# Two-layer block mixing gated recurrence, retention heads and matrix-memory heads

A Trainium2 kernel in raw Bass, and a series of changes to it. Each change is traced through the code, then its result is given.

The kernel runs two layers over a 1024-token sequence plus eight single-step samples; in each layer four retention heads and then four ml heads follow a gated linear recurrence. For every head the tensor, scalar and vector engines each run a `chunks` function of ten slots, in which eight 128-token chunks pass through scores, state update, normalisation and gating while the eight sample states stream through `cst`. The sync engine loads and stores states and operands, and Pool prepares the weight tiles that the gate groups multiply into PSUM banks 0 to 2. All ordering between engines is by counting semaphores, most opened with a credit of CR = 8, and every scalar and vector operation made through the helpers is followed by a drain.

## The inputs

The reference program's inputs, by name, type and shape:

~~~text
x_prompt: float32 [1, 1024, 1024]
x_sample: float32 [8, 1, 1024]
c_prompt: float32 [1, 1024]
c_sample: float32 [8, 1024]
state_rg_h: float32 [2, 8, 1024]
state_rg_conv: float32 [2, 8, 3, 1024]
state_ml_C: float32 [2, 8, 4, 256, 256]
state_ml_n: float32 [2, 8, 4, 256]
state_ml_m: float32 [2, 8, 4]
state_ml_conv: float32 [2, 8, 3, 1024]
state_ret_S: float32 [2, 8, 4, 256, 256]
w_ada: float32 [2, 1024, 3072]
b_ada: float32 [2, 3072]
norm_pre: float32 [2, 1024]
norm_post: float32 [2, 1024]
w_in: float32 [2, 1024, 11264]
rg_conv_w: float32 [2, 4, 1024]
rg_conv_b: float32 [2, 1024]
rg_w_a: float32 [2, 8, 128, 128]
rg_b_a: float32 [2, 1024]
rg_w_x: float32 [2, 8, 128, 128]
rg_b_x: float32 [2, 1024]
rg_lambda: float32 [2, 1024]
ml_conv_w: float32 [2, 4, 1024]
ml_conv_b: float32 [2, 1024]
ml_w_q: float32 [2, 4, 256, 256]
ml_w_k: float32 [2, 4, 256, 256]
ml_w_v: float32 [2, 4, 256, 256]
ml_w_if: float32 [2, 3072, 8]
ml_b_if: float32 [2, 8]
ml_skip: float32 [2, 1024]
ml_gn: float32 [2, 1024]
ret_gn: float32 [2, 1024]
w_out: float32 [2, 1024, 1024]
~~~

## The kernel

This version passes the check below. Parts that the changes do not touch are left out, as marked.

~~~python
from contextlib import ExitStack
import numpy as np
import concourse.bass as bass
from concourse import mybir
F32 = mybir.dt.float32
F32R = mybir.dt.float32r
ACT = mybir.ActivationFunctionType
ALU = mybir.AluOpType
P = 128
DEPTH, D, SEQ, NB = 2, 1024, 1024, 8
T = SEQ + NB
KT = D // P
NG, GW = 3, T // 3
HEADS, DH, CONV = 4, 256, 4
CH, NC = 128, SEQ // 128
EPS = 1e-6
RG_C = 8.0
PAST = 8192
NADA, NIN, NOUT = 3 * KT, 11 * KT, KT
NT = NIN + NOUT
XML0, RG0, RET0, ML0, OUT0 = 0, 8, 32, 72, 88
HCOL = 36
LOG1P_TERMS = [1.0 / n for n in (15, 13, 11, 9, 7, 5, 3)]
PAR = {}
# ... lines 25 to 30 left out
NPAR = _o
CR, CD = 8, 64
DMA_CREDIT = ("xsp0", "xsp1", "cs_st0", "cs_st1", "st_out")
N_PROJ = 3 * (NIN + NOUT)
def weight_order():
    xrg, zrg, xml, zml, q, k, v, g, ga, gb, gc = (range(8 * i, 8 * i + 8) for i in range(11))
    order = list(xml)
    for j in range(8):
        order += [xrg[j], zrg[j], ga[j]]
    for h in range(4):
        a, b = 2 * h, 2 * h + 1
        order += [q[a], q[b], k[a], k[b], v[a], v[b], g[a], gc[a], g[b], gc[b]]
    for h in range(4):
        a, b = 2 * h, 2 * h + 1
        order += [zml[a], gb[a], zml[b], gb[b]]
    return order
def build(nc, io):
    with ExitStack() as ctx:
        def sb(name, shape, dt=F32):
            return ctx.enter_context(nc.sbuf_tensor(name, shape, dt))
        def sem(name):
            return ctx.enter_context(nc.semaphore(name))
# ... lines 53 to 97 left out
        W_SIZE = 15720
        work = sb("work", [P, W_SIZE])
        def wv(off, n):
            assert off + n <= W_SIZE
            return work[:, off:off + n]
        wada = [wv(o, KT * P) for o in (0, T, 7 * T, 8 * T, 9 * T)] + [wraw[0][:, :]]
        NWA = len(wada)
# ... lines 105 to 139 left out
        psum = ctx.enter_context(nc.psum_tensor("psum", [P, 8, 512], F32))
        TK, ST, PN1, PN2, PS = 3, 4, 5, 6, 7
        own = {
            "pe": "mm ada_mm sq_used ab_mm gp_done tr_mm bc_mm rg_mm kv_mm st_mm num_mm ps_mm ht_mm qk_mm dm_mm vs_mm "
                  "vb_mm hs_mm red_mm osq_used",
            "act": "evac ada_out sqr rs_sqrt uH_ready wif_ready ab_out sig_done rows_in row_exp lam_exp "
                   "tr_out exr_exp bc_out rg_sig rg_ev rg_sq2 rg_sqrt kv_out in_done qk_ev vs_out "
                   "dm_exp cs_dec sq_done red_sqrt osq ors_sqrt",
            "dve": "ada_ready rs_var tmp_ready plane_ready zeroed xj_pad conv_done xc_ready row_abs lam_abs "
                   "stk_ready rg_xc rg_fac rg_y rope_done stt vw_done sd_done h_ready var_ready hn_ready ht_done "
                   "fold_zero g_mul xc_used br_done selh dm_arg dm_done dg_done cs_new red_in red_out ors_var xnew ldone",
            "pool": "hi_done split",
            "sp": "xsp0 xsp1 cs_st0 cs_st1 st_out sdone",
        }
        S = {n: sem(n) for names in own.values() for n in names.split()}
        for n in "settled ada_in0 ada_in1 ada_in2 ada_in3 ada_in4 ada_in5 const_in x_in par_in wraw0 wraw1 wt_in0 wt_in1 rgw_in0 rgw_in1 rope_in xc_in ml_in cs_in0 cs_in1 xt_in0 xt_in1 spill out_st".split():
            S[n] = sem(n)
        def open_balance(eng, who):
            for n in own[who].split():
                eng.sem_inc(S[n], CD if n in DMA_CREDIT else CR)
        def settle(eng):
            eng.sem_inc(S["settled"], 1)
        def pcol(name, i, n=1):
            return par[:, bass.ds(PAR[name][0] + i, n)]
        def tok(ap, g):
            return ap[:, g * GW:(g + 1) * GW]
        def gate_bank(n):
            return n if n < 3 else n % 2
        def evs(l, t, g):
            return l * N_PROJ + 3 * t + g + 1
        def mms(l, t, g):
            return (l * NT + t) * 3 + g + 1
        block = ctx.enter_context(nc.Block())
        def load_state(sp, n8, b):
            sp.wait_ge(S[f"cs_st{b % 2}"], CD + 64 * n8 + 16 * (b // 2))
            settle(sp)
            sp.wait_ge(S["hs_mm"], CR + 8 * n8 + b - 1)
            settle(sp)
            sp.dma_start(cst[b % 2][:, :, :], io["st_in"][n8, :, b]).then_inc(S[f"cs_in{b % 2}"], 16)
        @block.sync
        def _(sp):
# ... lines 181 to 188 left out
            with sp.Fori(0, DEPTH) as l:
# ... lines 190 to 205 left out
                with sp.Fori(0, KT // 2) as i:
                    for s in range(2):
# ... lines 208 to 210 left out
                        sp.wait_ge(S["xc_ready"], CR + KT * l + j + 1)
                        sp.dma_start(io["xc_d"][j], yj[s]).then_inc(S[f"xsp{s}"], 16)
                with sp.Fori(0, KT // 2) as i:
                    for s in range(2):
                        j = 2 * i + s
                        sp.wait_ge(S["rg_mm"], CR + 3 * (KT * l + j - 1))
                        sp.dma_start(rgw[s].rearrange("p m j -> p (m j)"), io["rgw"][l, j]).then_inc(S[f"rgw_in{s}"], 16)
                sp.wait_ge(S["rg_y"], CR + KT * l + KT)
                settle(sp)
                sp.dma_start(io["p_m"][l], mc[:, NC:NC + 1]).then_inc(S["out_st"], 16)
# ... lines 221 to 226 left out
                for ml in (False, True):
                    with sp.Fori(0, HEADS) as h:
                        n8 = 8 * l + 4 * ml + h
                        for b in range(2):
                            load_state(sp, n8, b)
                        if ml:
                            sp.wait_ge(S["xc_used"], CR + n8)
                            sp.wait_ge(S["xsp0"], CD + 128 * (l + 1))
                            sp.wait_ge(S["xsp1"], CD + 128 * (l + 1))
                            settle(sp)
                            sp.dma_start(wqk.rearrange("p m i j -> p (m i j)"), io["wqk"][l, h]).then_inc(S["xc_in"], 16)
                            for a in range(2):
                                sp.dma_start(xc2[:, a, :], io["xc_d"][2 * h + a]).then_inc(S["xc_in"], 16)
                            sp.dma_start(wvv.rearrange("p i e -> p (i e)"), io["wv"][l, h]).then_inc(S["ml_in"], 16)
                            sp.wait_ge(S["br_done"], CR + n8)
                            settle(sp)
                            for a in range(2):
                                sp.dma_start(vt[:, a, :], io["xml_d"][2 * h + a]).then_inc(S["ml_in"], 16)
                        for b in range(NB):
                            sp.wait_ge(S["cs_new"], CR + 8 * n8 + b + 1)
                            settle(sp)
                            sp.dma_start(io["s_st"][n8, :, b], cst[b % 2][:, :, :]).then_inc(S[f"cs_st{b % 2}"], 16)
                            if b + 2 < NB:
                                load_state(sp, n8, b + 2)
                        sp.wait_ge(S["stt"], CR + 9 * n8 + 9)
                        settle(sp)
                        sp.dma_start(io["p_st"][n8], st[:, :, 0:256]).then_inc(S["st_out"], 16)
# ... lines 254 to 301 left out
        def _(pe):
            open_balance(pe, "pe")
            def proj_group(l, t, s, g, hi=uH, lo=uL, bank=None, lag=3):
                if g == 0:
                    pe.wait_ge(S["split"], CR + l * NT + t + 1)
                pe.wait_ge(S["evac"], CR + evs(l, t, g) - lag)
                for k in range(KT):
                    for n, (w, x) in enumerate(((wH, hi), (wL, hi), (wH, lo))):
                        mm = pe.matmul(psum[:, g if bank is None else bank, 0:GW], w[s][:, k, :], x[:, k, g * GW:(g + 1) * GW],
                                       start=(k == 0 and n == 0), stop=(k == KT - 1 and n == 2))
                mm.then_inc(S["mm"], 1)
            def proj(l, t, s, lag=3):
                for g in range(NG):
                    proj_group(l, t, s, g, lag=lag)
            def proj_rising(l, t, first):
                pe.wait_ge(S["split"], CR + l * NT + t + 1)
                pe.wait_ge(S["evac"], CR + evs(l, t, 0) - 1)
                for k in range(KT):
                    pe.wait_ge(S["plane_ready"], CR + first + k + 1)
                    for g in range(NG):
                        for n, (w, x) in enumerate(((wH, uH), (wL, uH), (wH, uL))):
                            mm = pe.matmul(psum[:, g, 0:GW], w[0][:, k, :], x[:, k, g * GW:(g + 1) * GW],
                                           start=(k == 0 and n == 0), stop=(k == KT - 1 and n == 2))
                        if k == KT - 1:
                            mm.then_inc(S["mm"], 1)
            def gate_group(l, t0, n):
                proj_group(l, t0 + n // 3, (n // 3) % 2, n % 3, bank=gate_bank(n), lag=3 if n == 2 else 2)
# ... lines 329 to 331 left out
            with pe.Fori(0, DEPTH) as l:
# ... lines 333 to 361 left out
                def gate_sums(n, s):
                    pe.wait_ge(S["xc_ready"], CR + n + 1)
                    for g in range(NG):
                        pe.matmul(psum[0:HCOL, ST + g, 0:GW], fj[s][:, 0, :], tok(yj[s], g), start=False, stop=False,
                                  skip_group_check=True)
                        mm = pe.matmul(psum[0:HCOL, ST + g, 0:GW], fj[s][:, 1, :], xj[s][:, 3 + g * GW:3 + (g + 1) * GW],
                                       start=False, stop=True, skip_group_check=True)
                    mm.then_inc(S["gp_done"], 1)
# ... lines 370 to 409 left out
                def stage_a(n8, c, ml):
                    cs = slice(c * CH, (c + 1) * CH)
                    pe.wait_ge(S["kv_out"], CR + 8 * n8 + c)
                    for a in range(2):
                        pe.transpose(psum[:, TK, a * P:(a + 1) * P], kt[:, a, cs], ident[:, :])
                    for a in range(2):
                        if ml:
                            mm = pe.matmul(psum[:, TK, 256:512], vt[:, a, cs], wvv[:, a, :], start=(a == 0), stop=(a == 1))
                        else:
                            mm = pe.transpose(psum[:, TK, 256 + a * P:256 + (a + 1) * P], vt[:, a, cs], ident[:, :])
                    mm.then_inc(S["kv_mm"], 1)
                    pe.wait_ge(S["sd_done"], CR + 8 * n8 + c)
                    pe.wait_ge(S["ht_done"], CR + 8 * n8 + c - 2)
                    for a in range(2):
                        mm = pe.matmul(psum[:, ST, 0:CH], kt[:, a, cs], qt[:, a, cs], start=(a == 0), stop=(a == 1))
                    mm.then_inc(S["st_mm"], 1)
                def stage_b(n8, c, ml):
                    cs, e = slice(c * CH, (c + 1) * CH), 257 if ml else 256
                    pe.wait_ge(S["vw_done"], CR + 8 * n8 + c + 1)
                    pe.wait_ge(S["sd_done"], CR + 8 * n8 + c + 1)
                    pe.wait_ge(S["h_ready"], CR + 8 * n8 + c)
                    pe.wait_ge(S["in_done"], CR + 8 * n8 + c)
                    pe.wait_ge(S["stt"], CR + 9 * n8 + c + 1)
                    pe.matmul(psum[:, PN1, 0:e], sd[c % 2], vtok[c % 2][:, 0:e], start=True, stop=True)
                    if ml:
                        for a in range(2):
                            pe.matmul(psum[:, PN1, 300 + a:301 + a], ktok[c % 2][:, a * P:(a + 1) * P], vw[c % 2][:, 256:257],
                                      start=True, stop=True)
                    for a in range(2):
                        mm = pe.matmul(psum[:, PN2, 0:e], qt[:, a, cs], st[:, a, 0:e], start=(a == 0), stop=(a == 1))
                    mm.then_inc(S["num_mm"], 1)
                    for a in range(2):
                        mm = pe.matmul(psum[:, PS, 256 * a:256 * a + 256], ktok[c % 2][:, a * P:(a + 1) * P],
                                       vw[c % 2][:, 0:256], start=True, stop=True)
                    mm.then_inc(S["ps_mm"], 1)
                def stage_c(n8, c):
                    pe.wait_ge(S["hn_ready"], CR + 8 * n8 + c + 1)
                    pe.wait_ge(S["sd_done"], CR + 8 * n8 + min(c + 3, NC))
                    pe.wait_ge(S["ht_done"], CR + 8 * n8 + c)
                    for a in range(2):
                        mm = pe.transpose(psum[:, ST, (a + 1) * P:(a + 2) * P], hn[:, a * P:(a + 1) * P], ident[:, :])
                    mm.then_inc(S["ht_mm"], 1)
                def sample_rows(n8, b):
                    pe.wait_ge(S["dg_done"], CR + 8 * n8 + b + 1)
                    pe.matmul(psum[:, 2, 0:DH], ones[:, :], dg[:, :], start=True, stop=True).then_inc(S["vb_mm"], 1)
                def sample_query(n8, b):
                    pe.wait_ge(S["cs_new"], CR + 8 * n8 + b + 1)
                    for a in range(2):
                        o = 256 + a * NB + b
                        for d in range(2):
                            mm = pe.matmul(psum[:, 2, o:o + 1], cst[b % 2][:, d, a * P:(a + 1) * P], qs[:, 0, d, b:b + 1],
                                           start=(d == 0), stop=(d == 1))
                    mm.then_inc(S["hs_mm"], 1)
                def sample_sum(n8, r):
                    pe.wait_ge(S["red_in"], CR + 2 * n8 + 1 + r)
                    for d in range(2):
                        mm = pe.matmul(psum[:, TK, 16 * r:16 * r + 8], ones[:, :], sm2[:, 1 + r, 8 * d:8 * d + 8],
                                       start=(d == 0), stop=(d == 1))
                    mm.then_inc(S["red_mm"], 1)
                def chunks(l, h, n8, t0, ml):
                    for slot in range(NC + 2):
                        if slot < NC:
                            stage_a(n8, slot, ml)
                        if slot < NC:
                            gate_group(l, t0, slot + 3)
                        if slot >= 2:
                            stage_c(n8, slot - 2)
                        if 1 <= slot <= NC:
                            stage_b(n8, slot - 1, ml)
                            sample_query(n8, slot - 1)
                        if slot == 0 and ml:
                            pe.wait_ge(S["dg_done"], CR + 8 * n8 + 1)
                            for d in range(2):
                                mm = pe.matmul(psum[:, 2, 300:308], ones[:, :], sm2[:, 6, 8 * d:8 * d + 8],
                                               start=(d == 0), stop=(d == 1))
                        if slot < NC:
                            sample_rows(n8, slot)
                        if slot >= NC:
                            if slot == NC:
                                gate_group(l, t0, slot + 3)
                                pe.wait_ge(S["kv_out"], CR + 8 * n8 + NC)
                            sample_sum(n8, slot - NC)
                settle(pe)
                with pe.Fori(0, HEADS) as h:
# ... lines 494 to 497 left out
                    for n in range(3):
                        gate_group(l, t0 + 6, n)
                    pe.wait_ge(S["rope_done"], CR + n8 + 1)
                    pe.wait_ge(S["evac"], CR + evs(l, t0 + 5, 2))
                    chunks(l, h, n8, t0 + 6, False)
                settle(pe)
                with pe.Fori(0, HEADS) as h:
                    n8 = 8 * l + 4 + h
                    t0 = ML0 + 4 * h
                    for n in range(2):
                        gate_group(l, t0, n)
                    pe.wait_ge(S["selh"], CR + 5 * l + h + 1)
                    pe.wait_ge(S["ht_done"], CR + 8 * n8)
                    for a in range(2):
                        mm = pe.matmul(psum[:, PN2 + a, 0:512], selh[:, :], nmrow[:, 512 * a:512 * a + 512], start=True, stop=True)
                    mm.then_inc(S["dm_mm"], 1)
                    pe.wait_ge(S["xc_in"], 48 * (4 * l + h) + 48)
                    pe.wait_ge(S["red_out"], CR + n8)
                    for n in range(12):
                        m, a, g = n // 6, (n // 3) % 2, n % 3
                        pe.wait_ge(S["qk_ev"], CR + 12 * (4 * l + h) + n - 2)
                        for i in range(2):
                            mm = pe.matmul(psum[:, TK + n % 3, 0:GW], wqk[:, m, i, a * P:(a + 1) * P],
                                           xc2[:, i, g * GW:(g + 1) * GW], start=(i == 0), stop=(i == 1))
                        mm.then_inc(S["qk_mm"], 1)
                    pe.wait_ge(S["ml_in"], 48 * (4 * l + h) + 48)
                    pe.wait_ge(S["dm_arg"], CR + 4 * l + h + 1)
                    for a in range(2):
                        for i in range(2):
                            mm = pe.matmul(psum[:, PS, a * NB:(a + 1) * NB], wvv[:, i, a * P:(a + 1) * P], vt[:, i, SEQ:T],
                                           start=(i == 0), stop=(i == 1))
                    mm.then_inc(S["vs_mm"], 1)
                    gate_group(l, t0, 2)
                    pe.wait_ge(S["qk_ev"], CR + 12 * (4 * l + h) + 12)
                    pe.wait_ge(S["rope_done"], CR + n8 + 1)
                    pe.wait_ge(S["vs_out"], CR + 4 * l + h + 1)
                    chunks(l, h, n8, t0, True)
                for g in range(NG):
                    if g == 0:
                        pe.wait_ge(S["br_done"], CR + 8 * l + 8)
                    pe.matmul(psum[:, ST + g, 0:GW], zf[:, 0:1].to_broadcast([P, P]), ones[:, 0:1].to_broadcast([P, GW]),
                              start=True, stop=False, skip_group_check=True)
# ... lines 540 to 551 left out
        def _(act):
            open_balance(act, "act")
            def activate(*args, **kw):
                made = act.activation(*args, **kw)
                act.drain()
                return made
            def evacuate(l, t, dst, func=ACT.Copy, scale=1.0, groups=(0, 1, 2)):
                for g in groups:
                    act.wait_ge(S["mm"], CR + mms(l, t, g))
                    activate(dst[:, g * GW:(g + 1) * GW], psum[:, g, 0:GW], func, scale=scale).then_inc(S["evac"], 1)
            act.wait_ge(S["const_in"], 96)
            with act.Fori(0, DEPTH) as l:
# ... lines 564 to 609 left out
                with act.Fori(0, KT // 2) as i:
                    for s in range(2):
# ... lines 612 to 628 left out
                        activate(rg["r"], rg["a"], ACT.Square).then_inc(S["rg_sq2"], 1)
                        act.wait_ge(S["rg_fac"], CR + n + 1)
                        activate(rg["t"], rg["r"], ACT.Sqrt, scale=1.0).then_inc(S["rg_sqrt"], 1)
                for a in range(2):
                    act.wait_ge(S["tr_mm"], CR + 2 * l + a + 1)
                    src = psum[:, TK, 0:512].rearrange("p (c q x) -> p c q x", c=4, q=4)
                    activate(ucol[:, 4 * a:4 * a + 4, 0, :], src[:, :, 0, 0:4], ACT.Copy)
                    activate(ucol[:, 4 * a:4 * a + 4, 1:4, :], src[:, :, 1:4, 0:4], ACT.Exp).then_inc(S["tr_out"], 1)
                act.wait_ge(S["stk_ready"], CR + l + 1)
                activate(exr[:, :, :], exr[:, :, :], ACT.Exp).then_inc(S["exr_exp"], 1)
                act.wait_ge(S["bc_mm"], CR + l + 1)
                activate(bc[:, :, :, :].rearrange("p h a b -> p (h a b)"), psum[:, PN1, 0:128], ACT.Copy).then_inc(S["bc_out"], 1)
                def gate_out(l, n8, t0, n):
                    q, cs = n // 3, slice((n % 3) * GW, (n % 3 + 1) * GW)
                    if n == 0:
                        act.wait_ge(S["br_done"], CR + n8)
                    if n >= 3:
                        act.wait_ge(S["g_mul"], CR + 12 * n8 + n - 2)
                    act.wait_ge(S["mm"], CR + mms(l, t0 + q, n % 3))
                    if q % 2 == 0:
                        activate(tg[q // 2][:, cs], psum[:, gate_bank(n), 0:GW], ACT.Copy)
                    activate(tg[2][:, cs], psum[:, gate_bank(n), 0:GW], ACT.Sigmoid).then_inc(S["evac"], 1)
                def chunks(l, h, n8, t0, ml):
                    e = 257 if ml else 256
                    for slot in range(NC + 2):
                        if slot < NC:
                            b = slot
                            act.wait_ge(S["kv_mm"], CR + 8 * n8 + slot + 1)
                            act.wait_ge(S["ps_mm"], CR + 8 * n8 + slot - 1)
                            activate(ktok[slot % 2], psum[:, TK, 0:256], ACT.Copy)
                            activate(vtok[slot % 2][:, 0:256], psum[:, TK, 256:512], ACT.Copy).then_inc(S["kv_out"], 1)
                        if slot >= 2:
                            act.wait_ge(S["var_ready"], CR + 8 * n8 + slot - 1)
                            activate(sm[:, 13:14], sm[:, 12:13], ACT.Sqrt).then_inc(S["sq_done"], 1)
                        if slot < NC:
                            act.wait_ge(S[f"cs_in{b % 2}"], 64 * n8 + 16 * (b // 2) + 16)
                            settle(act)
                            sc = bc[:, bass.ds(h, 1), 1, b] if ml else rcol[:, bass.ds(12 + h, 1)]
                            activate(cst[b % 2][:, :, :], cst[b % 2][:, :, :], ACT.Copy, scale=sc).then_inc(S["cs_dec"], 1)
                        if slot <= NC:
                            gate_out(l, n8, t0, slot + 3)
                        if 1 <= slot <= NC:
                            c = slot - 1
                            act.wait_ge(S["num_mm"], CR + 8 * n8 + c + 1)
                            act.wait_ge(S["h_ready"], CR + 8 * n8 + c)
                            sc = ucol[:, c, 1, bass.ds(h, 1)] if ml else rcol[:, bass.ds(h, 1)]
                            settle(act)
                            activate(inter[:, 0:e], psum[:, PN2, 0:e], ACT.Copy, scale=sc).then_inc(S["in_done"], 1)
                    act.wait_ge(S["red_out"], CR + n8 + 1)
                    activate(sm2[:, 3, 8:16], sm2[:, 3, 0:8], ACT.Sqrt).then_inc(S["red_sqrt"], 1)
                with act.Fori(0, HEADS) as h:
                    n8 = 8 * l + h
                    t0 = RET0 + 10 * h
                    act.wait_ge(S["ps_mm"], CR + 8 * n8)
                    act.wait_ge(S["rg_y"], CR + KT * (l + 1))
                    for a in range(2):
                        evacuate(l, t0 + a, qt[:, a, :])
                    for a in range(2):
                        evacuate(l, t0 + 2 + a, kt[:, a, :], scale=DH ** -0.5)
                    act.wait_ge(S["br_done"], CR + n8)
                    for a in range(2):
                        evacuate(l, t0 + 4 + a, vt[:, a, :])
# ... lines 691 to 694 left out
                with act.Fori(0, HEADS) as h:
# ... lines 696 to 714 left out
                    chunks(l, h, n8, t0, True)
                act.wait_ge(S["br_done"], CR + 8 * l + 8)
                for k in range(KT):
                    activate(uH[:, k, :], xm[:, k, :], ACT.Copy).then_inc(S["uH_ready"], 1)
                act.wait_ge(S["plane_ready"], CR + 2 * KT * (l + 1))
                with act.Fori(0, KT // 2) as i:
                    for s in range(2):
                        j = 2 * i + s
                        n = KT * l + j
                        for g in range(NG):
                            act.wait_ge(S["mm"], CR + mms(l, OUT0 + j, g))
                            settle(act)
                            activate(xm[:, bass.ds(j, 1), g * GW:(g + 1) * GW], psum[:, g, 0:GW].unsqueeze(1), ACT.Copy).then_inc(S["evac"], 1)
                        act.wait_ge(S["osq_used"], CR + n - 1)
                        settle(act)
                        activate(sq[s].unsqueeze(1), xm[:, bass.ds(j, 1), :], ACT.Square).then_inc(S["osq"], 1)
                act.wait_ge(S["ors_var"], CR + l + 1)
                activate(rs, rs, ACT.Sqrt).then_inc(S["ors_sqrt"], 1)
        @block.vector
        def _(dve):
            open_balance(dve, "dve")
            def fenced(op):
                def run(*args, **kw):
                    made = op(*args, **kw)
                    dve.drain()
                    return made
                return run
            tt, ts, stt_, cp, rec, scan, memset, bn_stats, bn_aggr, nop = map(fenced, (
                nc.vector.tensor_tensor, nc.vector.tensor_scalar, nc.vector.scalar_tensor_tensor, nc.vector.tensor_copy,
                nc.vector.reciprocal, nc.vector.tensor_tensor_scan, nc.vector.memset, nc.vector.bn_stats,
                nc.vector.bn_aggr, nc.vector.engine_nop))
            def log1p(z, z2, p):
                ts(p, z2, LOG1P_TERMS[0], None, ALU.mult)
                for c in LOG1P_TERMS[1:]:
                    stt_(p, p, c, z2, ALU.add, ALU.mult)
                stt_(p, p, 1.0, z, ALU.add, ALU.mult)
            def conv(x, y, name, j, state, new, pout):
                w = "rg_conv_w" if name == "rg" else "ml_conv_w"
                b = "rg_conv_b" if name == "rg" else "ml_conv_b"
                ts(y, x[:, 3:3 + T], pcol(w, 3 * KT + j), pcol(b, j), ALU.mult, ALU.add)
                for tap in (2, 1, 0):
                    stt_(y[:, 0:SEQ], x[:, tap:tap + SEQ], pcol(w, tap * KT + j), y[:, 0:SEQ], ALU.mult, ALU.add)
                    stt_(y[:, SEQ:T].unsqueeze(1), state[:, bass.ds(j, 1), tap, :], pcol(w, tap * KT + j),
                         y[:, SEQ:T].unsqueeze(1), ALU.mult, ALU.add)
                cp(new[:, bass.ds(j, 1), 0:2, :], state[:, bass.ds(j, 1), 1:3, :])
                cp(new[:, bass.ds(j, 1), 2, :], x[:, 3 + SEQ:3 + T].unsqueeze(1))
                return cp(pcn[:, pout, bass.ds(j, 1), :], x[:, SEQ:SEQ + 3].unsqueeze(1))
            memset(zf[:, :], 0.0)
            memset(mc[:, 0:1], 0.0).then_inc(S["zeroed"], 1)
            with dve.Fori(0, DEPTH) as l:
# ... lines 765 to 767 left out
                lam = pcol("rg_lambda", 0, KT)
                stt_(sm[:, 16:24], lam, -1.0, lam, ALU.mult, ALU.max).then_inc(S["lam_abs"], 1)
                dve.wait_ge(S["lam_exp"], CR + l + 1)
                ts(sm[:, 24:32], sm[:, 16:24], 2.0, None, ALU.add)
# ... lines 772 to 789 left out
                def low(k):
                    dve.wait_ge(S["uH_ready"], CR + 2 * KT * l + k + 1)
                    tt(uL[:, k, :], tmp_n[k % 2], uH[:, k, :].bitcast(F32), ALU.subtract).then_inc(S["plane_ready"], 1)
# ... lines 793 to 817 left out
                R = row
# ... lines 819 to 854 left out
                with dve.Fori(0, KT // 2) as i:
                    for s in range(2):
# ... lines 857 to 859 left out
                        dve.wait_ge(S["rg_mm"], CR + 3 * n)
                        conv(rgx, rg["xc"], "rg", j, rcs, rcsn, 0).then_inc(S["rg_xc"], 1)
                        dve.wait_ge(S["rg_sig"], CR + n + 1)
                        tt(rg["z"], rg["z"], rg["sz"], ALU.mult)
                        tt(rg["z"], rg["z"], rg["sg"], ALU.mult)
                        dve.wait_ge(S["rg_sq2"], CR + n + 1)
                        stt_(rg["r"], rg["r"], 1.0, rg["t"], ALU.add, ALU.mult).then_inc(S["rg_fac"], 1)
                        tt(rg["i"], rg["i"], rg["xc"], ALU.mult)
                        dve.wait_ge(S["rg_sqrt"], CR + n + 1)
                        tt(rg["i"], rg["i"], rg["t"], ALU.mult)
                        scan(rg["h"][:, 0:SEQ], rg["a"][:, 0:SEQ], rg["i"][:, 0:SEQ], 0.0, ALU.mult, ALU.add)
                        tt(rg["h"][:, SEQ:T].unsqueeze(1), rg["a"][:, SEQ:T].unsqueeze(1), rh0[:, bass.ds(j, 1), :], ALU.mult)
                        tt(rg["h"][:, SEQ:T], rg["h"][:, SEQ:T], rg["i"][:, SEQ:T], ALU.add)
                        cp(rhn[:, bass.ds(j, 1), :], rg["h"][:, SEQ - 1:T].unsqueeze(1))
                        tt(xm[:, bass.ds(j, 1), :], rg["h"].unsqueeze(1), rg["z"].unsqueeze(1), ALU.mult).then_inc(S["rg_y"], 1)
                def chunks(l, h, n8, t0, ml):
                    e = 257 if ml else 256
                    for slot in range(NC + 2):
                        if slot < NC:
                            sample_value(n8, slot)
                        if slot >= 2:
                            dve.wait_ge(S["sq_done"], CR + 8 * n8 + slot - 1)
                            rec(sm[:, 14:15], sm[:, 13:14])
                            ts(hn[:, 0:256], hn[:, 0:256], sm[:, 6:7], sm[:, 14:15], ALU.subtract, ALU.mult).then_inc(S["hn_ready"], 1)
                        if slot < NC:
                            c = slot
                            dve.wait_ge(S["st_mm"], CR + 8 * n8 + c + 1)
                            if ml:
                                tt(sd[c % 2], psum[:, ST, 0:CH], dm[:, c * CH:(c + 1) * CH], ALU.mult).then_inc(S["sd_done"], 1)
                            else:
                                tt(sd[c % 2].unsqueeze(1), psum[:, ST, 0:CH].unsqueeze(1), dret[:, bass.ds(h, 1), :],
                                   ALU.mult).then_inc(S["sd_done"], 1)
                        if slot < NC:
                            c = slot
                            dve.wait_ge(S["kv_out"], CR + 8 * n8 + c + 1)
                            dve.wait_ge(S["ps_mm"], CR + 8 * n8 + c - 1)
                            if c == 0 and ml:
                                memset(vtok[0][:, 256:257], 1.0)
                                memset(vtok[1][:, 256:257], 1.0)
                            w = ucol[:, c, 3, bass.ds(h, 1)] if ml else rcol[:, bass.ds(4 + h, 1)]
                            ts(vw[c % 2][:, 0:e], vtok[c % 2][:, 0:e], w, None, ALU.mult).then_inc(S["vw_done"], 1)
                        if slot >= 2:
                            c = slot - 2
                            dve.wait_ge(S["ht_mm"], CR + 8 * n8 + c + 1)
                            for a in range(2):
                                src = psum[:, ST, (a + 1) * P:(a + 2) * P]
                                dst = vt[:, a, c * CH:(c + 1) * CH]
                                if ml:
                                    o = stt_(dst, src, pcol("ml_gn", 2 * h + a), xc2[:, a, c * CH:(c + 1) * CH], ALU.mult, ALU.add)
                                else:
                                    o = ts(dst, src, pcol("ret_gn", 2 * h + a), None, ALU.mult)
                            o.then_inc(S["ht_done"], 1)
                        if 1 <= slot <= NC:
                            c = slot - 1
                            dve.wait_ge(S["ps_mm"], CR + 8 * n8 + c + 1)
                            dec = bc[:, bass.ds(h, 1), 0, c] if ml else rcol[:, bass.ds(8 + h, 1)]
                            if ml:
                                stt_(st[:, :, 256], st[:, :, 256], dec, psum[:, PN1, 300:302], ALU.mult, ALU.add)
                                if c == NC - 1:
                                    cp(pn[:, :], st[:, :, 256])
                            stt_(st[:, :, 0:256], st[:, :, 0:256], dec, psum[:, PS, 0:512].rearrange("p (a e) -> p a e", a=2),
                                 ALU.mult, ALU.add).then_inc(S["stt"], 1)
                            dve.wait_ge(S["in_done"], CR + 8 * n8 + c + 1)
                            dve.wait_ge(S["ht_mm"], CR + 8 * n8 + c)
                            tt(hn[:, 0:e], inter[:, 0:e], psum[:, PN1, 0:e], ALU.add).then_inc(S["h_ready"], 1)
                            bn_stats(sm[:, 0:6], hn[:, 0:256])
                            if ml:
                                stt_(sm[:, 10:11], hn[:, 256:257], -1.0, hn[:, 256:257], ALU.mult, ALU.max)
                            bn_aggr(sm[:, 6:8], sm[:, 0:6])
                            if ml:
                                ts(sm[:, 10:11], sm[:, 10:11], ucol[:, c, 2, bass.ds(h, 1)], None, ALU.max)
                                ts(sm[:, 11:12], sm[:, 10:11], sm[:, 10:11], EPS, ALU.mult, ALU.mult)
                            ts(sm[:, 12:13], sm[:, 7:8], sm[:, 11:12] if ml else EPS, None, ALU.add).then_inc(S["var_ready"], 1)
                        if slot <= NC:
                            gate_mul(l, n8, t0, slot + 3)
                        if slot < NC:
                            sample_update(n8, slot)
                        if slot == NC:
                            sample_heads(l, h, n8, ml)
                        if slot == NC + 1:
                            sample_norm(l, h, n8, ml)
                def gate_mul(l, n8, t0, n):
                    cs = slice((n % 3) * GW, (n % 3 + 1) * GW)
                    dve.wait_ge(S["evac"], CR + evs(l, t0 + n // 3, n % 3))
                    x = tg[n // 6][:, cs]
                    tt(x, x, tg[2][:, cs], ALU.mult).then_inc(S["g_mul"], 1)
                def sample_value(n8, b):
                    dve.wait_ge(S["vb_mm"], CR + 8 * n8 + b)
                    tt(dg[:, :].rearrange("p (a e) -> p a e", a=2), ident[:, :].unsqueeze(1).to_broadcast([P, 2, P]),
                       qs[:, 2, :, b:b + 1].to_broadcast([P, 2, P]), ALU.mult).then_inc(S["dg_done"], 1)
                def sample_update(n8, b):
                    dve.wait_ge(S["vb_mm"], CR + 8 * n8 + b + 1)
                    dve.wait_ge(S["cs_dec"], CR + 8 * n8 + b + 1)
                    for d in range(2):
                        v = cst[b % 2][:, d, :]
                        o = stt_(v, psum[:, 2, 0:DH], qs[:, 1, d, b:b + 1], v, ALU.mult, ALU.add)
                    o.then_inc(S["cs_new"], 1)
                def sample_heads(l, h, n8, ml):
                    hs = sm2[:, 1, :]
                    hs3 = hs.rearrange("p (a b) -> p a b", a=2)
                    dve.wait_ge(S["hs_mm"], CR + 8 * n8 + NB)
                    o = cp(hs, psum[:, 2, 256:272])
                    if ml:
                        o = cp(sm2[:, 4, 8:16], psum[:, 2, 300:308])
                    o.then_inc(S["red_in"], 1)
                    if ml:
                        stt_(sm2[:, 4, 0:8], sm2[:, 4, 8:16], -1.0, sm2[:, 4, 8:16], ALU.mult, ALU.max)
                        tt(sm2[:, 4, 0:8].unsqueeze(1), sm2[:, 4, 0:8].unsqueeze(1), bc[:, bass.ds(h, 1), 3, :], ALU.max)
                        tt(sm2[:, 4, 8:16], sm2[:, 4, 0:8], sm2[:, 4, 0:8], ALU.mult)
                    dve.wait_ge(S["red_mm"], CR + 2 * n8 + 1)
                    ts(sm2[:, 5, 0:8], psum[:, TK, 0:8], 1.0 / DH, None, ALU.mult)
                    tt(hs3, hs3, sm2[:, 5, 0:8].unsqueeze(1).to_broadcast([P, 2, NB]), ALU.subtract)
                    tt(sm2[:, 2, :], hs, hs, ALU.mult).then_inc(S["red_in"], 1)
                def sample_norm(l, h, n8, ml):
# ... lines 974 to 976 left out
                    if ml:
                        ts(sm2[:, 3, 0:8], psum[:, TK, 16:24], 1.0 / DH, None, ALU.mult)
                        stt_(sm2[:, 3, 0:8], sm2[:, 4, 8:16], EPS, sm2[:, 3, 0:8], ALU.mult, ALU.add).then_inc(S["red_out"], 1)
                    else:
                        ts(sm2[:, 3, 0:8], psum[:, TK, 16:24], 1.0 / DH, EPS, ALU.mult, ALU.add).then_inc(S["red_out"], 1)
                    dve.wait_ge(S["red_sqrt"], CR + n8 + 1)
                    rec(sm2[:, 5, 8:16], sm2[:, 3, 8:16])
# ... lines 984 to 990 left out
                def merge(l, h, n8):
                    tt(vt, vt, tg01, ALU.mult)
                    x2 = xm[:, bass.ds(2 * h, 2), :]
                    tt(x2, x2, vt, ALU.add).then_inc(S["br_done"], 1)
                settle(dve)
                with dve.Fori(0, HEADS) as h:
# ... lines 997 to 1011 left out
                    cp(qs[:, 2, :, :], vt[:, :, SEQ:T])
                    memset(st, 0.0).then_inc(S["stt"], 1)
                    nop().then_inc(S["rope_done"], 1)
                    for n in range(3):
                        gate_mul(l, n8, t0 + 6, n)
                    chunks(l, h, n8, t0 + 6, False)
                    merge(l, h, n8)
                cp(selh[:, :], ident[0:4, 0:1].to_broadcast([4, P])).then_inc(S["selh"], 1)
                settle(dve)
                with dve.Fori(0, HEADS) as h:
                    n8 = 8 * l + 4 + h
                    hh = 4 * l + h
                    t0 = ML0 + 4 * h
                    dve.wait_ge(S["dm_mm"], CR + hh + 1)
                    for c in range(NC):
                        o = ts(dm[:, c * CH:(c + 1) * CH], psum[:, PN2 + c // 4, (c % 4) * CH:(c % 4 + 1) * CH],
                               ucol[:, c, 0, bass.ds(h, 1)], 0.0, ALU.add, ALU.min)
                    o.then_inc(S["dm_arg"], 1)
                    dve.wait_ge(S["st_out"], CD + 48 * n8)
                    memset(st, 0.0).then_inc(S["stt"], 1)
                    dve.wait_ge(S["dm_exp"], CR + hh + 1)
                    d3 = dm.rearrange("p (c t) -> p c t", c=NC)
                    tt(d3, d3, mask[:, :].unsqueeze(1).to_broadcast([P, NC, CH]), ALU.mult)
                    dve.wait_ge(S["vs_out"], CR + hh + 1)
                    cp(qs[:, 0, :, :], qt[:, :, SEQ:T])
                    cp(qs[:, 1, :, :], kt[:, :, SEQ:T])
                    nn3 = sm2[:, 6, :].rearrange("p (a b) -> p a b", a=2)
                    d8 = bc[:, bass.ds(h, 1), 1, :].to_broadcast([P, 2, NB])
                    w8 = bc[:, bass.ds(h, 1), 2, :].to_broadcast([P, 2, NB])
                    tt(mnn[:, :, :], mn0[:, bass.ds(h, 1), :, :].rearrange("p o a b -> p (o a) b"), d8, ALU.mult)
                    tt(nn3, qs[:, 1, :, :], w8, ALU.mult)
                    tt(qs[:, 2, :, :], qs[:, 2, :, :], w8, ALU.mult)
                    tt(mnn[:, :, :], mnn[:, :, :], nn3, ALU.add)
                    tt(nn3, mnn[:, :, :], qs[:, 0, :, :], ALU.mult)
                    nop().then_inc(S["rope_done"], 1)
                    for n in range(3):
                        gate_mul(l, n8, t0, n)
                    chunks(l, h, n8, t0, True)
                    cp(selh[:, :], ident[0:4, bass.ds(h + 1, 1)].to_broadcast([4, P])).then_inc(S["selh"], 1)
                    merge(l, h, n8)
                for k in range(KT):
                    dve.wait_ge(S["uH_ready"], CR + 2 * KT * l + KT + k + 1)
                    tt(uL[:, k, :], xm[:, k, :], uH[:, k, :].bitcast(F32), ALU.subtract).then_inc(S["plane_ready"], 1)
                dve.wait_ge(S["osq_used"], CR + KT * (l + 1))
                ts(rs.rearrange("p (g t) -> p g t", g=NG), psum[:, ST:ST + NG, 0:GW], 1.0 / D, EPS, ALU.mult, ALU.add).then_inc(S["ors_var"], 1)
                dve.wait_ge(S["ors_sqrt"], CR + l + 1)
                rec(rs, rs)
# ... lines 1059 to 1066 left out
_OUTS = {
# ... lines 1068 to 1072 left out
_SCRATCH = {"xkeep": (P, KT, T), "xml_d": (KT, P, T), "xc_d": (KT, P, T)}
# ... lines 1074 to 1129 left out
def kernel(**inputs):
# ... lines 1131 to 1134 left out
    io = {n: nc.dram_tensor("in_" + n, x.shape, mybir.dt.from_np(x.dtype), kind="ExternalInput").ap() for n, x in arrays.items()}
    io |= {n: nc.dram_tensor("out_" + n, s, F32, kind="ExternalOutput").ap() for n, s in _OUTS.items()}
    io |= {n: nc.dram_tensor("tmp_" + n, s, F32, kind="Internal").ap() for n, s in _SCRATCH.items()}
# ... lines 1138 to 1155 left out
~~~

## The check

Each version is built for the chip and then run in the instruction-level simulator with its race detector on. The run must end, and the outputs must be finite and agree with the reference within bounds. A version can fail by a data race (a PSUM bank conflict among them), a semaphore race, a deadlock, NaN or inf, wrong values, a read of memory that it has not written, or a refusal by the build. The simulator fills memory that was never written with NaN and refuses most reads of bytes that still belong to an earlier tile.

## Change 1, to the kernel above

~~~diff
--- before.py
+++ after.py
@@ -143,10 +143,10 @@
             "pe": "mm ada_mm sq_used ab_mm gp_done tr_mm bc_mm rg_mm kv_mm st_mm num_mm ps_mm ht_mm qk_mm dm_mm vs_mm "
                   "vb_mm hs_mm red_mm osq_used",
             "act": "evac ada_out sqr rs_sqrt uH_ready wif_ready ab_out sig_done rows_in row_exp lam_exp "
-                   "tr_out exr_exp bc_out rg_sig rg_ev rg_sq2 rg_sqrt kv_out in_done qk_ev vs_out "
+                   "tr_out exr_exp bc_out rg_sig rg_ev rg_sq2 rg_sqrt kv_out vw_done in_done qk_ev vs_out "
                    "dm_exp cs_dec sq_done red_sqrt osq ors_sqrt",
             "dve": "ada_ready rs_var tmp_ready plane_ready zeroed xj_pad conv_done xc_ready row_abs lam_abs "
-                   "stk_ready rg_xc rg_fac rg_y rope_done stt vw_done sd_done h_ready var_ready hn_ready ht_done "
+                   "stk_ready rg_xc rg_fac rg_y rope_done stt sd_done h_ready var_ready hn_ready ht_done "
                    "fold_zero g_mul xc_used br_done selh dm_arg dm_done dg_done cs_new red_in red_out ors_var xnew ldone",
             "pool": "hi_done split",
             "sp": "xsp0 xsp1 cs_st0 cs_st1 st_out sdone",
@@ -657,6 +657,8 @@
                             act.wait_ge(S["ps_mm"], CR + 8 * n8 + slot - 1)
                             activate(ktok[slot % 2], psum[:, TK, 0:256], ACT.Copy)
                             activate(vtok[slot % 2][:, 0:256], psum[:, TK, 256:512], ACT.Copy).then_inc(S["kv_out"], 1)
+                            w = ucol[:, slot, 3, bass.ds(h, 1)] if ml else rcol[:, bass.ds(4 + h, 1)]
+                            activate(vw[slot % 2][:, 0:e], vtok[slot % 2][:, 0:e], ACT.Copy, scale=w).then_inc(S["vw_done"], 1)
                         if slot >= 2:
                             act.wait_ge(S["var_ready"], CR + 8 * n8 + slot - 1)
                             activate(sm[:, 13:14], sm[:, 12:13], ACT.Sqrt).then_inc(S["sq_done"], 1)
@@ -743,6 +745,8 @@
                 nc.vector.tensor_tensor, nc.vector.tensor_scalar, nc.vector.scalar_tensor_tensor, nc.vector.tensor_copy,
                 nc.vector.reciprocal, nc.vector.tensor_tensor_scan, nc.vector.memset, nc.vector.bn_stats,
                 nc.vector.bn_aggr, nc.vector.engine_nop))
+            tt_, ts_, stt1, bn_stats_, bn_aggr_ = (nc.vector.tensor_tensor, nc.vector.tensor_scalar,
+                                                   nc.vector.scalar_tensor_tensor, nc.vector.bn_stats, nc.vector.bn_aggr)
             def log1p(z, z2, p):
                 ts(p, z2, LOG1P_TERMS[0], None, ALU.mult)
                 for c in LOG1P_TERMS[1:]:
@@ -880,24 +884,15 @@
                         if slot >= 2:
                             dve.wait_ge(S["sq_done"], CR + 8 * n8 + slot - 1)
                             rec(sm[:, 14:15], sm[:, 13:14])
-                            ts(hn[:, 0:256], hn[:, 0:256], sm[:, 6:7], sm[:, 14:15], ALU.subtract, ALU.mult).then_inc(S["hn_ready"], 1)
+                            ts_(hn[:, 0:256], hn[:, 0:256], sm[:, 6:7], sm[:, 14:15], ALU.subtract, ALU.mult).then_inc(S["hn_ready"], 1)
                         if slot < NC:
                             c = slot
                             dve.wait_ge(S["st_mm"], CR + 8 * n8 + c + 1)
                             if ml:
-                                tt(sd[c % 2], psum[:, ST, 0:CH], dm[:, c * CH:(c + 1) * CH], ALU.mult).then_inc(S["sd_done"], 1)
+                                tt_(sd[c % 2], psum[:, ST, 0:CH], dm[:, c * CH:(c + 1) * CH], ALU.mult).then_inc(S["sd_done"], 1)
                             else:
-                                tt(sd[c % 2].unsqueeze(1), psum[:, ST, 0:CH].unsqueeze(1), dret[:, bass.ds(h, 1), :],
+                                tt_(sd[c % 2].unsqueeze(1), psum[:, ST, 0:CH].unsqueeze(1), dret[:, bass.ds(h, 1), :],
                                    ALU.mult).then_inc(S["sd_done"], 1)
-                        if slot < NC:
-                            c = slot
-                            dve.wait_ge(S["kv_out"], CR + 8 * n8 + c + 1)
-                            dve.wait_ge(S["ps_mm"], CR + 8 * n8 + c - 1)
-                            if c == 0 and ml:
-                                memset(vtok[0][:, 256:257], 1.0)
-                                memset(vtok[1][:, 256:257], 1.0)
-                            w = ucol[:, c, 3, bass.ds(h, 1)] if ml else rcol[:, bass.ds(4 + h, 1)]
-                            ts(vw[c % 2][:, 0:e], vtok[c % 2][:, 0:e], w, None, ALU.mult).then_inc(S["vw_done"], 1)
                         if slot >= 2:
                             c = slot - 2
                             dve.wait_ge(S["ht_mm"], CR + 8 * n8 + c + 1)
@@ -905,9 +900,9 @@
                                 src = psum[:, ST, (a + 1) * P:(a + 2) * P]
                                 dst = vt[:, a, c * CH:(c + 1) * CH]
                                 if ml:
-                                    o = stt_(dst, src, pcol("ml_gn", 2 * h + a), xc2[:, a, c * CH:(c + 1) * CH], ALU.mult, ALU.add)
+                                    o = stt1(dst, src, pcol("ml_gn", 2 * h + a), xc2[:, a, c * CH:(c + 1) * CH], ALU.mult, ALU.add)
                                 else:
-                                    o = ts(dst, src, pcol("ret_gn", 2 * h + a), None, ALU.mult)
+                                    o = ts_(dst, src, pcol("ret_gn", 2 * h + a), None, ALU.mult)
                             o.then_inc(S["ht_done"], 1)
                         if 1 <= slot <= NC:
                             c = slot - 1
@@ -952,7 +947,7 @@
                     dve.wait_ge(S["cs_dec"], CR + 8 * n8 + b + 1)
                     for d in range(2):
                         v = cst[b % 2][:, d, :]
-                        o = stt_(v, psum[:, 2, 0:DH], qs[:, 1, d, b:b + 1], v, ALU.mult, ALU.add)
+                        o = stt1(v, psum[:, 2, 0:DH], qs[:, 1, d, b:b + 1], v, ALU.mult, ALU.add)
                     o.then_inc(S["cs_new"], 1)
                 def sample_heads(l, h, n8, ml):
                     hs = sm2[:, 1, :]
@@ -1033,6 +1028,8 @@
                     d3 = dm.rearrange("p (c t) -> p c t", c=NC)
                     tt(d3, d3, mask[:, :].unsqueeze(1).to_broadcast([P, NC, CH]), ALU.mult)
                     dve.wait_ge(S["vs_out"], CR + hh + 1)
+                    for s in range(2):
+                        memset(vtok[s][:, 256:257], 1.0)
                     cp(qs[:, 0, :, :], qt[:, :, SEQ:T])
                     cp(qs[:, 1, :, :], kt[:, :, SEQ:T])
                     nn3 = sm2[:, 6, :].rearrange("p (a b) -> p a b", a=2)
~~~

The scaling of vtok into vw moves from the vector to the scalar engine, the writes of ones to vtok column 256 move ahead of chunks, and several vector operations lose their drain. Two things are to be checked: whether column 256 of both vtok buffers is written before the scalar engine reads it, and whether every vector-engine reader of an undrained result in hn, vt or cst is separated from its writer.

In the ml loop `memset(vtok[s][:, 256:257], 1.0)` runs for s = 0 and 1, each drained, and `nop().then_inc(S["rope_done"], 1)` follows. PE waits for rope_done at `CR + n8 + 1` before `chunks`, then raises kv_mm, which ACT awaits before it touches vtok. ACT itself writes only columns 0:256. Both columns of ones therefore precede the scaling and last for all eight chunks.

For hn, `ts_` raises hn_ready, stage_c waits for it and raises ht_mm, and the next vector access, `tt(hn[:, 0:e], ...)`, follows a wait for that ht_mm. For vt, each slot writes its own 128 columns; merge reads them after sample_norm, whose `rec` is drained. For cst, sample_query(b) waits for cs_new, load_state(b + 2) for hs_mm, ACT for cs_in and sample_update(b + 2) for cs_dec. cs_new sits on the second half; the Trainium skill's page "PSUM — Partial Sum Buffer" says VectorE's queue is strict FIFO and an engine-attached increment fires on completion, so the first half, issued ahead of it, is finished too.

Verdict: it passes the check.

Result: the version passed the check.

## Change 2, to the kernel above

~~~diff
--- before.py
+++ after.py
@@ -478,7 +478,6 @@
                             stage_b(n8, slot - 1, ml)
                             sample_query(n8, slot - 1)
                         if slot == 0 and ml:
-                            pe.wait_ge(S["dg_done"], CR + 8 * n8 + 1)
                             for d in range(2):
                                 mm = pe.matmul(psum[:, 2, 300:308], ones[:, :], sm2[:, 6, 8 * d:8 * d + 8],
                                                start=(d == 0), stop=(d == 1))
~~~

The tensor engine no longer waits on dg_done before the slot 0 matmuls that sum sm2[:, 6] into psum bank 2, columns 300:308. Two things are to be checked: whether another wait orders the vector engine's write of sm2[:, 6] before these matmuls, and whether another wait orders the scalar engine's reads of gate group 2 from bank 2 before they overwrite it.

`nn3` is `sm2[:, 6, :]`. Its last write, `tt(nn3, mnn[:, :, :], qs[:, 0, :, :], ALU.mult)`, is drained, and `nop().then_inc(S["rope_done"], 1)` follows it. PE executes `pe.wait_ge(S["rope_done"], CR + n8 + 1)` before `chunks`, so the operand is ordered without dg_done.

`gate_bank(2)` is 2. ACT's gate_out for n = 2 reads `psum[:, 2, 0:GW]` with Copy and then Sigmoid, which raises evac to its count l * N_PROJ + 3 * t0 + 3. PE's evac wait before the sums is in gate group 3: tile t0 + 1, g = 0, lag 2, so l * N_PROJ + 3 * t0 + 2, which is group 1. stage_a(0) awaits only the previous head's counts, qk_ev and vs_out count evacuations of matmuls that PE issues before gate group 2, and rope_done rises before DVE's gate_mul of group 2. sample_rows awaits dg_done only after the sums.

PE thus writes bank 2 while ACT may still be reading it. The Trainium skill's page "PSUM — Partial Sum Buffer" makes two engines on one bank and quadrant an error.

Verdict: it fails with a data race.

Result: the version failed with a data race.

~~~text
PsumBankConflict: PSUM bank conflict (core 0): PE WRITE(psum) and the earlier Activation READ(psum) both use PSUM bank 2, partitions 0-31, and nothing orders them: the earlier instruction is Activation instruction #567 and engine PE is only synchronized with Activation instructions through #565. Two engines may not access one 2048-byte PSUM bank within the same 32-partition quadrant at the same time, reads included and whether or not their bytes overlap (here partitions 0-127 on Activation and 0-127 on PE): the bank is one single-ported RAM per partition and the hardware does not arbitrate. On trn2 the NEFF runs to completion and NRT reports TRAINIUM_NC_ERROR_TYPE_PSUM_COLLISION (NRT_EXEC_COMPLETED_WITH_ERR, code 1004), a colliding read can return corrupted data and a colliding Activation or DVE write is mostly dropped; measured for every pairing of a PE write, an Activation read or write and a DVE read or write in one block, clean across quadrants and across banks. Order the two with a semaphore wait, or put them on different banks. (neuron-cc's scheduler fences such pairs, in a pass concourse does not run; Tile serializes the accesses to each PSUM bank.)
[cut]
~~~

## Change 3, on top of change 1

~~~diff
--- before.py
+++ after.py
@@ -884,15 +884,24 @@
                         if slot >= 2:
                             dve.wait_ge(S["sq_done"], CR + 8 * n8 + slot - 1)
                             rec(sm[:, 14:15], sm[:, 13:14])
-                            ts_(hn[:, 0:256], hn[:, 0:256], sm[:, 6:7], sm[:, 14:15], ALU.subtract, ALU.mult).then_inc(S["hn_ready"], 1)
+                            ts(hn[:, 0:256], hn[:, 0:256], sm[:, 6:7], sm[:, 14:15], ALU.subtract, ALU.mult).then_inc(S["hn_ready"], 1)
                         if slot < NC:
                             c = slot
                             dve.wait_ge(S["st_mm"], CR + 8 * n8 + c + 1)
                             if ml:
-                                tt_(sd[c % 2], psum[:, ST, 0:CH], dm[:, c * CH:(c + 1) * CH], ALU.mult).then_inc(S["sd_done"], 1)
+                                tt(sd[c % 2], psum[:, ST, 0:CH], dm[:, c * CH:(c + 1) * CH], ALU.mult).then_inc(S["sd_done"], 1)
                             else:
-                                tt_(sd[c % 2].unsqueeze(1), psum[:, ST, 0:CH].unsqueeze(1), dret[:, bass.ds(h, 1), :],
+                                tt(sd[c % 2].unsqueeze(1), psum[:, ST, 0:CH].unsqueeze(1), dret[:, bass.ds(h, 1), :],
                                    ALU.mult).then_inc(S["sd_done"], 1)
+                        if slot < NC:
+                            c = slot
+                            dve.wait_ge(S["kv_out"], CR + 8 * n8 + c + 1)
+                            dve.wait_ge(S["ps_mm"], CR + 8 * n8 + c - 1)
+                            if c == 0 and ml:
+                                memset(vtok[0][:, 256:257], 1.0)
+                                memset(vtok[1][:, 256:257], 1.0)
+                            w = ucol[:, c, 3, bass.ds(h, 1)] if ml else rcol[:, bass.ds(4 + h, 1)]
+                            ts(vw[c % 2][:, 0:e], vtok[c % 2][:, 0:e], w, None, ALU.mult).then_inc(S["vw_done"], 1)
                         if slot >= 2:
                             c = slot - 2
                             dve.wait_ge(S["ht_mm"], CR + 8 * n8 + c + 1)
@@ -917,14 +926,14 @@
                             dve.wait_ge(S["in_done"], CR + 8 * n8 + c + 1)
                             dve.wait_ge(S["ht_mm"], CR + 8 * n8 + c)
                             tt(hn[:, 0:e], inter[:, 0:e], psum[:, PN1, 0:e], ALU.add).then_inc(S["h_ready"], 1)
-                            bn_stats(sm[:, 0:6], hn[:, 0:256])
+                            (bn_stats_ if ml else bn_stats)(sm[:, 0:6], hn[:, 0:256])
                             if ml:
                                 stt_(sm[:, 10:11], hn[:, 256:257], -1.0, hn[:, 256:257], ALU.mult, ALU.max)
-                            bn_aggr(sm[:, 6:8], sm[:, 0:6])
+                            (bn_aggr_ if ml else bn_aggr)(sm[:, 6:8], sm[:, 0:6])
                             if ml:
                                 ts(sm[:, 10:11], sm[:, 10:11], ucol[:, c, 2, bass.ds(h, 1)], None, ALU.max)
                                 ts(sm[:, 11:12], sm[:, 10:11], sm[:, 10:11], EPS, ALU.mult, ALU.mult)
-                            ts(sm[:, 12:13], sm[:, 7:8], sm[:, 11:12] if ml else EPS, None, ALU.add).then_inc(S["var_ready"], 1)
+                            ts_(sm[:, 12:13], sm[:, 7:8], sm[:, 11:12] if ml else EPS, None, ALU.add).then_inc(S["var_ready"], 1)
                         if slot <= NC:
                             gate_mul(l, n8, t0, slot + 3)
                         if slot < NC:
@@ -937,10 +946,10 @@
                     cs = slice((n % 3) * GW, (n % 3 + 1) * GW)
                     dve.wait_ge(S["evac"], CR + evs(l, t0 + n // 3, n % 3))
                     x = tg[n // 6][:, cs]
-                    tt(x, x, tg[2][:, cs], ALU.mult).then_inc(S["g_mul"], 1)
+                    tt_(x, x, tg[2][:, cs], ALU.mult).then_inc(S["g_mul"], 1)
                 def sample_value(n8, b):
                     dve.wait_ge(S["vb_mm"], CR + 8 * n8 + b)
-                    tt(dg[:, :].rearrange("p (a e) -> p a e", a=2), ident[:, :].unsqueeze(1).to_broadcast([P, 2, P]),
+                    tt_(dg[:, :].rearrange("p (a e) -> p a e", a=2), ident[:, :].unsqueeze(1).to_broadcast([P, 2, P]),
                        qs[:, 2, :, b:b + 1].to_broadcast([P, 2, P]), ALU.mult).then_inc(S["dg_done"], 1)
                 def sample_update(n8, b):
                     dve.wait_ge(S["vb_mm"], CR + 8 * n8 + b + 1)
~~~

The vector engine's computation of vw returns to chunks, some drains are restored, and others are removed around bn_stats, bn_aggr, var_ready, gate_mul and sample_value. Two things are to be checked: whether the writes of vw and the increments of vw_done from all engines match stage_b's waits, and whether a drain separates bn_stats_ from bn_aggr_ and bn_aggr_ from the read of sm[:, 7:8].

ACT's `chunks` still scales into `vw[slot % 2][:, 0:e]` and raises vw_done, and DVE now does the same into `vw[c % 2][:, 0:e]`. Before its write DVE waits for st_mm, for kv_out at `CR + 8 * n8 + c + 1` and for ps_mm at `CR + 8 * n8 + c - 1`. kv_out is attached to ACT's vtok copy, one operation ahead of ACT's write of vw. At c = 0 the st_mm and ps_mm counts come from PE work that does not need this vw.

So in slot 0 of the first retention head DVE passes as soon as vtok is copied and writes the same 256 columns of vw[0] that ACT is writing; no wait orders the two. A second fault follows: vw_done rises 16 times a head where stage_b counts 8, so stage_b(1) is satisfied by chunk 0's pair. stage_b begins in slot 1, and the double write is already in slot 0.

The drains hold: `stt_` stands between `bn_stats_` and `bn_aggr_`, and two drained `ts` stand before the read of `sm[:, 7:8]`.

Verdict: it fails with a data race.

Result: the version failed with a data race.

~~~text
RaceCondition: Single-core race (core 0)
WRITE(work) without proper synchronization with prior op WRITE(work) which is Activation instruction #266, but this WRITE is only synchronized with Activation instructions through #265.
Prior Instruction I-5311 : ACT Activation out=[dt.float32@work_set+14436:[[15720, 128], [1, 256]]] in=[dt.float32@work_set+13922:[[15720, 128], [1, 256]], 0, dt.float32@rcol_set:R[Activation_tmp_5309][[16, 128], [1, 1]], 0] func=ActivationFunctionType.Copy  update:S[vw_done]++1
[cut]
~~~

## Change 4, on top of change 1

~~~diff
--- before.py
+++ after.py
@@ -917,14 +917,14 @@
                             dve.wait_ge(S["in_done"], CR + 8 * n8 + c + 1)
                             dve.wait_ge(S["ht_mm"], CR + 8 * n8 + c)
                             tt(hn[:, 0:e], inter[:, 0:e], psum[:, PN1, 0:e], ALU.add).then_inc(S["h_ready"], 1)
-                            bn_stats(sm[:, 0:6], hn[:, 0:256])
+                            (bn_stats_ if ml else bn_stats)(sm[:, 0:6], hn[:, 0:256])
                             if ml:
                                 stt_(sm[:, 10:11], hn[:, 256:257], -1.0, hn[:, 256:257], ALU.mult, ALU.max)
-                            bn_aggr(sm[:, 6:8], sm[:, 0:6])
+                            (bn_aggr_ if ml else bn_aggr)(sm[:, 6:8], sm[:, 0:6])
                             if ml:
                                 ts(sm[:, 10:11], sm[:, 10:11], ucol[:, c, 2, bass.ds(h, 1)], None, ALU.max)
                                 ts(sm[:, 11:12], sm[:, 10:11], sm[:, 10:11], EPS, ALU.mult, ALU.mult)
-                            ts(sm[:, 12:13], sm[:, 7:8], sm[:, 11:12] if ml else EPS, None, ALU.add).then_inc(S["var_ready"], 1)
+                            ts_(sm[:, 12:13], sm[:, 7:8], sm[:, 11:12] if ml else EPS, None, ALU.add).then_inc(S["var_ready"], 1)
                         if slot <= NC:
                             gate_mul(l, n8, t0, slot + 3)
                         if slot < NC:
@@ -937,10 +937,10 @@
                     cs = slice((n % 3) * GW, (n % 3 + 1) * GW)
                     dve.wait_ge(S["evac"], CR + evs(l, t0 + n // 3, n % 3))
                     x = tg[n // 6][:, cs]
-                    tt(x, x, tg[2][:, cs], ALU.mult).then_inc(S["g_mul"], 1)
+                    tt_(x, x, tg[2][:, cs], ALU.mult).then_inc(S["g_mul"], 1)
                 def sample_value(n8, b):
                     dve.wait_ge(S["vb_mm"], CR + 8 * n8 + b)
-                    tt(dg[:, :].rearrange("p (a e) -> p a e", a=2), ident[:, :].unsqueeze(1).to_broadcast([P, 2, P]),
+                    tt_(dg[:, :].rearrange("p (a e) -> p a e", a=2), ident[:, :].unsqueeze(1).to_broadcast([P, 2, P]),
                        qs[:, 2, :, b:b + 1].to_broadcast([P, 2, P]), ALU.mult).then_inc(S["dg_done"], 1)
                 def sample_update(n8, b):
                     dve.wait_ge(S["vb_mm"], CR + 8 * n8 + b + 1)
~~~

The drains go from bn_stats and bn_aggr in the ml branch, and from the var_ready operation, gate_mul and sample_value in both branches. Two things are to be checked: whether a drained operation stands between each undrained write of sm and the vector engine's next read of it, and whether the undrained writes of tg and dg complete before merge and sample_rows read them.

In the ml branch `bn_stats_` writes `sm[:, 0:6]`, the drained `stt_` on `sm[:, 10:11]` comes next, and only then does `bn_aggr_` read those columns. `bn_aggr_` writes `sm[:, 6:8]`; two drained `ts` follow before `ts_` reads `sm[:, 7:8]`. The retention branch keeps both drains. `sm[:, 12:13]` is read by ACT after var_ready, and DVE waits for sq_done before writing it again. Each vector read of sm therefore has a drain ahead of it.

gate_mul(n) with n // 3 odd rereads what gate_mul(n - 3) wrote. ACT's gate_out(n) waits for g_mul at `CR + 12 * n8 + n - 2`, which covers index n - 3, and then raises the evac that gate_mul(n) awaits. The last one, n = 11 in slot 8, is followed by the drained `cp` of sample_heads before merge. sample_rows waits for dg_done, and the Trainium skill's page "PSUM — Partial Sum Buffer" says an increment attached to an engine instruction fires on completion. sample_value(b + 1) waits for vb_mm before reusing dg.

Verdict: it passes the check.

Result: the version passed the check.
